# Two-half layout of the split weight tiles (`hi`/`lo`) filled by `split(..., gap=True)` in the fused layer

A Trainium2 kernel in Tile, reviewed for correctness before it was run.

## The reference

~~~python
import math
import jax, jax.numpy as jnp
from jax import lax
import numpy as np
D_MODEL = 1024
BATCH = 1
SEQ = 256
DEPTH = 1
GLA_HEADS = 4
GLA_DK = D_MODEL // 16
GLA_DV = D_MODEL // 8
GLA_LOWRANK = 16
GLA_TAU = 16.0
GLA_CHUNK = 64
MOBA_HEADS = 4
MOBA_DH = 128
MOBA_BLOCK = 256
MOBA_TOPK = 3
MOBA_QCHUNK = 32
NUM_BUCKETS = 32
MAX_DISTANCE = 128
MAX_EXACT = NUM_BUCKETS // 2
D_FF = 2816
FFN_RES = 0.5
EPS = 1e-6
N_MOD = 9
GLA_QK_W = GLA_HEADS * GLA_DK
GLA_V_W = GLA_HEADS * GLA_DV
MOBA_W = MOBA_HEADS * MOBA_DH
IN_SIZES = (GLA_QK_W, GLA_QK_W, GLA_V_W, GLA_LOWRANK, GLA_V_W, MOBA_W, MOBA_W, MOBA_W, D_MODEL, D_MODEL)
IN_WIDTH = sum(IN_SIZES)
kernel_name = "hybrid_gla_moba_macaron_adaln"
def rmsnorm(x, g):
    xf = x.astype(jnp.float32)
    y = xf * lax.rsqrt(jnp.mean(xf * xf, axis=-1, keepdims=True) + EPS) * g.astype(jnp.float32)
    return y.astype(x.dtype)
def modulate(x, shift, scale):
    return x * (1.0 + scale[:, None, :]) + shift[:, None, :]
def swiglu(x, w_gate, w_up, w_down):
    return (jax.nn.silu(x @ w_gate) * (x @ w_up)) @ w_down
def rel_bucket(dist):
    n = jnp.maximum(dist, 0)
    nf = jnp.maximum(n, 1).astype(jnp.float32)
    large = MAX_EXACT + (jnp.log(nf / MAX_EXACT) / math.log(MAX_DISTANCE / MAX_EXACT)
                         * (NUM_BUCKETS - MAX_EXACT)).astype(jnp.int32)
    large = jnp.minimum(large, NUM_BUCKETS - 1)
    return jnp.where(n < MAX_EXACT, n, large)
def gla_chunked(q, k, v, log_a):
    B, H, S, dk = q.shape
    dv = v.shape[-1]
    nc = S // GLA_CHUNK
    def to_chunks(t):
        return jnp.moveaxis(t.astype(jnp.float32).reshape(B, H, nc, GLA_CHUNK, t.shape[-1]), 2, 0)
    causal = jnp.tril(jnp.ones((GLA_CHUNK, GLA_CHUNK), dtype=bool))
    def step(state, inp):
        qc, kc, vc, gc = inp
        b = jnp.cumsum(gc, axis=2)
        o_inter = jnp.einsum('bhcd,bhde->bhce', qc * jnp.exp(b), state)
        diff = b[:, :, :, None, :] - b[:, :, None, :, :]
        decay = jnp.exp(jnp.where(causal[:, :, None], diff, -jnp.inf))
        attn = jnp.einsum('bhid,bhijd,bhjd->bhij', qc, decay, kc)
        o = o_inter + jnp.einsum('bhij,bhje->bhie', attn, vc)
        b_last = b[:, :, -1:, :]
        state = (jnp.exp(b_last[:, :, 0, :])[..., None] * state
                 + jnp.einsum('bhcd,bhce->bhde', kc * jnp.exp(b_last - b), vc))
        return state, o
    state0 = jnp.zeros((B, H, dk, dv), jnp.float32)
    _, o = lax.scan(step, state0, (to_chunks(q), to_chunks(k), to_chunks(v), to_chunks(log_a)))
    return jnp.moveaxis(o, 0, 2).reshape(B, H, S, dv)
def moba_attention(q, k, v, rel_bias):
    B, H, S, dh = q.shape
    nb = -(-S // MOBA_BLOCK)
    s_pad = nb * MOBA_BLOCK
    pad = ((0, 0), (0, 0), (0, s_pad - S), (0, 0))
    q = q.astype(jnp.float32)
    k = jnp.pad(k.astype(jnp.float32), pad)
    v = jnp.pad(v.astype(jnp.float32), pad)
    k_blocks = k.reshape(B, H, nb, MOBA_BLOCK, dh)
    v_blocks = v.reshape(B, H, nb, MOBA_BLOCK, dh)
    k_mean = jnp.mean(k_blocks, axis=3)
    topk = min(MOBA_TOPK, nb)
    scale = dh ** -0.5
    head_ix = jnp.arange(H)[None, :, None, None, None]
    gather = jax.vmap(jax.vmap(lambda blocks, ix: blocks[ix]))
    def chunk(ci):
        start = ci * MOBA_QCHUNK
        q_c = lax.dynamic_slice_in_dim(q, start, MOBA_QCHUNK, axis=2)
        q_pos = start + jnp.arange(MOBA_QCHUNK)
        cur = start // MOBA_BLOCK
        gate = jnp.einsum('bhqd,bhnd->bhqn', q_c, k_mean)
        gate = jnp.where(jnp.arange(nb) < cur, gate, -jnp.inf)
        _, sel = lax.top_k(gate, topk)
        sel_valid = jnp.arange(topk) < cur
        k_sel = gather(k_blocks, sel)
        v_sel = gather(v_blocks, sel)
        sel_pos = sel[..., None] * MOBA_BLOCK + jnp.arange(MOBA_BLOCK)
        sel_bias = rel_bias[head_ix, rel_bucket(q_pos[:, None, None] - sel_pos)]
        s_sel = jnp.einsum('bhqd,bhqrkd->bhqrk', q_c, k_sel) * scale + sel_bias
        s_sel = jnp.where(sel_valid[:, None], s_sel, -jnp.inf)
        own_start = cur * MOBA_BLOCK
        k_own = lax.dynamic_slice_in_dim(k, own_start, MOBA_BLOCK, axis=2)
        v_own = lax.dynamic_slice_in_dim(v, own_start, MOBA_BLOCK, axis=2)
        rel = q_pos[:, None] - (own_start + jnp.arange(MOBA_BLOCK))[None, :]
        s_own = jnp.einsum('bhqd,bhkd->bhqk', q_c, k_own) * scale + rel_bias[:, rel_bucket(rel)]
        s_own = jnp.where(rel >= 0, s_own, -jnp.inf)
        n_sel = topk * MOBA_BLOCK
        logits = jnp.concatenate([s_sel.reshape(B, H, MOBA_QCHUNK, n_sel), s_own], axis=-1)
        p = jax.nn.softmax(logits, axis=-1)
        p_sel = p[..., :n_sel].reshape(B, H, MOBA_QCHUNK, topk, MOBA_BLOCK)
        p_own = p[..., n_sel:]
        return (jnp.einsum('bhqrk,bhqrkd->bhqd', p_sel, v_sel)
                + jnp.einsum('bhqk,bhkd->bhqd', p_own, v_own))
    out = lax.map(chunk, jnp.arange(S // MOBA_QCHUNK))
    return jnp.transpose(out, (1, 2, 0, 3, 4)).reshape(B, H, S, dh)
def token_mixing(u, w_in, w_gla_lr, b_gla_lr, gla_norm, rel_bias, w_br_gla, w_br_moba, w_out):
    B, S, _ = u.shape
    proj = u @ w_in
    offsets = np.cumsum(IN_SIZES)[:-1].tolist()
    gq, gk, gv, glr, gog, mq, mk, mv, ga, gb = jnp.split(proj, offsets, axis=-1)
    def heads(t, n):
        return t.reshape(B, S, n, -1).transpose(0, 2, 1, 3)
    log_a = jax.nn.log_sigmoid((glr @ w_gla_lr + b_gla_lr).astype(jnp.float32)) / GLA_TAU
    o_a = gla_chunked(heads(gq, GLA_HEADS) * (GLA_DK ** -0.5), heads(gk, GLA_HEADS),
                      heads(gv, GLA_HEADS), heads(log_a, GLA_HEADS))
    o_a = rmsnorm(o_a.transpose(0, 2, 1, 3), gla_norm)
    o_a = o_a * jax.nn.silu(gog.reshape(B, S, GLA_HEADS, GLA_DV).astype(jnp.float32))
    y_a = o_a.reshape(B, S, GLA_V_W).astype(u.dtype) @ w_br_gla
    o_b = moba_attention(heads(mq, MOBA_HEADS), heads(mk, MOBA_HEADS), heads(mv, MOBA_HEADS), rel_bias)
    y_b = o_b.transpose(0, 2, 1, 3).reshape(B, S, MOBA_W).astype(u.dtype) @ w_br_moba
    merged = jax.nn.sigmoid(ga) * y_a + jax.nn.sigmoid(gb) * y_b
    return merged @ w_out
def setup_inputs(seed: int = 0) -> dict:
    key = jax.random.key(seed)
    ks = jax.random.split(key, 24)
    L, D, F = DEPTH, D_MODEL, D_FF
    nrm = lambda k, shape, fan_in: jax.random.normal(k, shape, jnp.float32) * (fan_in ** -0.5)
    gain = lambda k, shape: 1.0 + 0.05 * jax.random.normal(k, shape, jnp.float32)
    return {
        "x": jax.random.normal(ks[0], (BATCH, SEQ, D), jnp.float32),
        "c": jax.random.normal(ks[1], (BATCH, D), jnp.float32),
        "w_ada": nrm(ks[2], (L, D, N_MOD * D), D) * 0.5,
        "b_ada": 0.01 * jax.random.normal(ks[3], (L, N_MOD * D), jnp.float32),
        "norm_ff1": gain(ks[4], (L, D)),
        "w_ff1_gate": nrm(ks[5], (L, D, F), D),
        "w_ff1_up": nrm(ks[6], (L, D, F), D),
        "w_ff1_down": nrm(ks[7], (L, F, D), F),
        "norm_mix": gain(ks[8], (L, D)),
        "w_in": nrm(ks[9], (L, D, IN_WIDTH), D),
        "w_gla_lr": nrm(ks[10], (L, GLA_LOWRANK, GLA_QK_W), GLA_LOWRANK),
        "b_gla_lr": 0.1 * jax.random.normal(ks[11], (L, GLA_QK_W), jnp.float32),
        "gla_norm": gain(ks[12], (L, GLA_DV)),
        "rel_bias": 0.5 * jax.random.normal(ks[13], (MOBA_HEADS, NUM_BUCKETS), jnp.float32),
        "w_br_gla": nrm(ks[14], (L, GLA_V_W, D), GLA_V_W),
        "w_br_moba": nrm(ks[15], (L, MOBA_W, D), MOBA_W),
        "w_out": nrm(ks[16], (L, D, D), D),
        "norm_ff2": gain(ks[17], (L, D)),
        "w_ff2_gate": nrm(ks[18], (L, D, F), D),
        "w_ff2_up": nrm(ks[19], (L, D, F), D),
        "w_ff2_down": nrm(ks[20], (L, F, D), F),
        "norm_final": gain(ks[21], (D,)),
    }
def reference(x, c, w_ada, b_ada, norm_ff1, w_ff1_gate, w_ff1_up, w_ff1_down, norm_mix, w_in,
              w_gla_lr, b_gla_lr, gla_norm, rel_bias, w_br_gla, w_br_moba, w_out, norm_ff2,
              w_ff2_gate, w_ff2_up, w_ff2_down, norm_final):
    h = x
    c_act = jax.nn.silu(c)
    for l in range(DEPTH):
        mod = c_act @ w_ada[l] + b_ada[l]
        sh1, sc1, g1, sh2, sc2, g2, sh3, sc3, g3 = jnp.split(mod, N_MOD, axis=-1)
        u = modulate(rmsnorm(h, norm_ff1[l]), sh1, sc1)
        h = h + FFN_RES * g1[:, None, :] * swiglu(u, w_ff1_gate[l], w_ff1_up[l], w_ff1_down[l])
        u = modulate(rmsnorm(h, norm_mix[l]), sh2, sc2)
        h = h + g2[:, None, :] * token_mixing(u, w_in[l], w_gla_lr[l], b_gla_lr[l], gla_norm[l], rel_bias,
                                              w_br_gla[l], w_br_moba[l], w_out[l])
        u = modulate(rmsnorm(h, norm_ff2[l]), sh3, sc3)
        h = h + FFN_RES * g3[:, None, :] * swiglu(u, w_ff2_gate[l], w_ff2_up[l], w_ff2_down[l])
    return rmsnorm(h, norm_final)
_drawn_inputs = setup_inputs
def setup_inputs(seed=0):
    import zlib
    import numpy as np
    out = dict(_drawn_inputs(seed))
    spreads = {}
    factors = {'b_ada': 6.799,
     'norm_ff1': 7.526,
     'norm_mix': 4.831,
     'b_gla_lr': 8.0,
     'gla_norm': 8.0,
     'rel_bias': 3.555,
     'norm_ff2': 7.758}
    for name, (base, spread) in spreads.items():
        noise = np.random.default_rng([zlib.crc32(name.encode()), seed]).standard_normal(out[name].shape)
        drawn = base * np.exp(spread * noise) if base else spread * noise
        out[name] = __import__('jax').numpy.asarray(drawn.astype(out[name].dtype))
    for name, factor in factors.items():
        out[name] = (out[name] * factor).astype(out[name].dtype)
    return out
~~~

## The kernel before

This version read memory that it had not written, or went out of bounds:

~~~text
RuntimeError: Attempt to read data for sbuf tensor hi_79_641 (id: 81) accessed memory that's partially uninitialized
~~~

Parts that the change does not touch are left out, as marked.

~~~python
import math
from contextlib import ExitStack
import numpy as np
import concourse.bass as bass
import concourse.tile as tile
from concourse import mybir
from concourse._compat import with_exitstack
F32 = mybir.dt.float32
F32R = mybir.dt.float32r
I32 = mybir.dt.int32
AF = mybir.ActivationFunctionType
ALU = mybir.AluOpType
P = 128
S = 256
D = 1024
F = 2816
KD = D // P
NF = F // P
LEAD = 8
NATIVE = 2
WARM = (1, 1)
LOADS = """a00 a01 l00 l01 a10 a11 l10 l11 a20 a21 l20 l21 a30 a31 l30 l31 a40 a41 l40 l41 a50 a51 l50 l51 a60
         a61 l60 l61 a70 a71 l70 l71"""
LEADING = """h00 m0 n0 u0 b c0 r00 v0 n1 h01 r01 h10 d10 d11 m1 u1 c1 r10 v1 n2 h11 r11 p0 x00 x01 h20 d20 d21 m2
         u2 c2 r20 v2 n3 h21 r21 p1 x10 x11 h30 d30 d31 m3 u3 c3 r30 v3 n4 h31 r31 p2 x20 x21 h40
         d40 d41 m4 u4 c4 r40 v4 n5 h41 r41 p3 x30 x31 h50 d50 d51 m5 u5 c5 r50 v5 n6 h51 r51 p4 x40
         x41 h60 d60 d61 m6 u6 c6 r60 v6 n7 h61 r61 p5 x50 x51 h70 d70 d71 m7 u7 c7 r70 v7 h71 r71
         p6 x60 x61 A A p7 x70 x71"""
LED = "g0 g0 g1 g0 g1 A g2 g4 g2 g3 g1 g2 g3 A g4 g3 g5 g6 g5 g7 g6 g4 g7 g6 g7 g5"
Q1_AT = (2, 4, 6, 7, 7, 10, 11, 11, 13, 16, 16, 17, 18, 22)
Q2_AT = (4, 9, 13)
Q3_AT = (1, 3, 14, 17)
SW = S + 2
UP = 320
SUM_AT = 4
SPREAD_AT = 6
RAW = 4
HL = 6
MID = 10
AHEAD = 30
NLEV = 7
AHEAD1 = 5
AHEAD2 = 4
AHEAD3 = 6
AHEAD4 = 5
MIX = """F lowrank F logits qk F logs F lparts F diag dset D0 M0 F D1 F L0 D2 M1 F X0 L1 K0 F Q M2 F K1 F D3
         L2 F M3 K2 F S0 X1 soft0 L3 F S1 exps0 K3 soft1 F div0 F exps1 Q div1 F F Q T0 F A0 ap0 Q
         T1 F A1 lin0 Q lin1 lg0 lg1 F Q sums F F ap1 F norm0 norm1 Q F"""
PLAN1 = """n1 n0 h1 n2 n3 h0 h2 l1 l0 n4 q1 h3 q0 h4 n5 n6 q3 n7 a0 a1 l2 q2 q4 h7 q5 h5 l3 q7 h6 a2 a3 a4 a5
         q6 a6 a7 l7 l5 l4 l6"""
PLAN2 = """n0 n1 h0 h1 n2 q2 q1 n3 q0 l1 n4 h4 h2 h3 l0 n5 q3 a0 a1 h5 l2 n6 n7 h6 a2 h7 a3 q5 q4 l3 a4 q6 a5
         q7 l5 l6 l4 a6 l7 a7"""
LAST = """n0 q0 n1 a0 n2 n3 q1 q2 a1 a2 q3 s1 s2 n4 a3 q4 n5 n6 s0 n7 q5 q6 q7 s3 a4 s6 a5 a6 s4 s5 s7 a7"""
MOD1 = "A A n0 h0 n1 h1 n2 l0 h2 l1 n3 h3 l2 n4 n5 l3 h4 l4 h5 n7 l5 n6 A h7 h6 l6 l7 A b"
MOD2 = "A A n0 n1 n2 s h0 l0 h1 l1 n3 h2 n4 h3 l2 h4 l3 n5 h5 l4 n6 h6 l5 n7 h7 l6 l7 A b"
START2 = "t i0 i1 i2 A o s0 s2 m0 g m1 g r0 r1 g"
GV = 528
EPS = 1e-6
NEG = -1e30
NREL = 384
MOBA_SCALE = 128 ** -0.5
GLA_SCALE = 64 ** -0.5
ACCUM = [(j // 2, slice((j % 2) * S, (j % 2 + 1) * S)) for j in range(7)] + [(4, slice(0, S))]
C_BADA, C_N1, C_NM, C_N2, C_NF, C_C, C_GN = 0, 72, 80, 88, 96, 104, 112
N_COLS = 113
@with_exitstack
def hybrid_layer(ctx: ExitStack, tc: tile.TileContext, xT, cols, ident_d, tri_d, mask_d, onehot_d,
                 relT, wlr, ada, lead, gu1, dn1, win, gv, mv, gbr, wout, gu2, dn2, out):
    nc = tc.nc
    DEP = mybir.DependencyInfo(mybir.DependencyClass.NoSync, mybir.DependencyReason.DATA)
    cst = ctx.enter_context(tc.tile_pool(name="cst", bufs=1))
    wp = ctx.enter_context(tc.tile_pool(name="wp", bufs=1))
    wk = ctx.enter_context(tc.tile_pool(name="wk", bufs=1))
    dr = ctx.enter_context(tc.tile_pool(name="dr", bufs=1, space=bass.MemoryType.DRAM))
    pp = ctx.enter_context(tc.tile_pool(name="pp", bufs=1, space=bass.MemoryType.PSUM))
    def behind_of(x, other):
        if other is not None:
            tc.add_manual_dep(x.ins, other.ins.name, DEP, reason="order of issue")
        return x
    class InOrder:
        def __init__(self, engine):
            self.engine, self.last, self.on = engine, None, False
        def __getattr__(self, op):
            def call(*args, **kw):
                x = getattr(self.engine, op)(*args, **kw)
                if self.on:
                    behind_of(x, self.last)
                self.last = x if self.on else None
                return x
            return call
    vec, act, ten = InOrder(nc.vector), InOrder(nc.scalar), InOrder(nc.tensor)
    def in_order(on, *engines):
        for e in engines:
            e.on, e.last = on, None
    n_made = [0]
    def name(s):
        n_made[0] += 1
        return f"{s}_{n_made[0]}"
    def bank():
        return pp.tile([P, 512], F32, tag="b", name=name("b"), bufs=8)
    wk.tile([P, 48], F32, tag="off", name="off", bufs=1)
    def big():
        return wk.tile([P, KD, S], F32, tag="b8", name=name("b8"), bufs=2)
    def parts_tile():
        t = wk.tile([P, KD, 2, UP], F32R, tag="ub", name=name("ub"), bufs=1)
        return t[:, :, 0], t[:, :, 1]
    def mid(shape, dt=F32):
        return wk.tile(shape, dt, tag="s4", name=name("s4"), bufs=MID)
    def row(shape=(P, S), dt=F32, tag="r1", bufs=6):
        return wk.tile(list(shape), dt, tag=tag, name=name(tag), bufs=bufs)
    def blk(i):
        return slice(i * P, (i + 1) * P)
    IN_TURN = [k + 4 * i for k in range(4) for i in range(2)]
    def wblk(i):
        return slice(i * P + i // 4 * 32, (i + 1) * P + i // 4 * 32)
    def play(order, ops):
        for word in order.split():
            op = word.rstrip("0123456789")
            ops[op](*[int(x) for x in word[len(op):]])
    def raw_tile():
        return wp.tile([P, 4 * GV], F32, tag="raw", name=name("raw"), bufs=RAW)
    def load(src, width=2048, parts=1):
        t = raw_tile()
        for i in range(parts):
            sl = slice(i * width // parts, (i + 1) * width // parts)
            nc.sync.dma_start(t[:, sl], src[:, sl] if parts > 1 else src)
        return t
    def split(raw, lo, width=1024, later=False, gap=False):
        hi = wp.tile([P, 2 * GV], F32R, tag="hi", name=name("hi"), bufs=HL)
        low = wp.tile([P, 2 * GV], F32R, tag="lo", name=name("lo"), bufs=HL)
        src, to_hi, to_lo = raw[:, lo:lo + width], hi[:, :width], low[:, :width]
        if gap:
            src = src.rearrange("p (a b) -> p a b", a=2)
            to_hi, to_lo = (t.rearrange("p (a b) -> p a b", a=2)[:, :, :4 * P] for t in (hi, low))
        with tc.high_priority(AHEAD):
            act.activation(to_hi, src, AF.Copy)
        def rest():
            with tc.high_priority(AHEAD):
                vec.tensor_tensor(out=to_lo, in0=src, in1=to_hi, op=ALU.subtract)
        if later:
            return (hi, low), rest
        rest()
        return hi, low
    def split_rows(dst_hi, dst_lo, src):
        act.activation(dst_hi, src, AF.Copy)
        vec.tensor_tensor(out=dst_lo, in0=src, in1=dst_hi, op=ALU.subtract)
    opened, last_mm = {}, [None]
    def mm(out_ap, bank_t, lhsT, rhs, stop=False):
        first = id(bank_t) not in opened
        i = ten.matmul(out_ap, lhsT, rhs, start=first, stop=stop, skip_group_check=True)
        last_mm[0] = i
        if first:
            opened[id(bank_t)] = (i, bank_t)
        else:
            tc.add_manual_dep(i.ins, opened[id(bank_t)][0].ins.name, DEP, reason="the bank's first matmul")
        return i
    def mm3(out_ap, bank_t, w, wsl, a, stop=False):
        wh, wl = w
        ah, al = a
        mm(out_ap, bank_t, wh[:, wsl], ah)
        mm(out_ap, bank_t, wh[:, wsl], al)
        mm(out_ap, bank_t, wl[:, wsl], ah, stop=stop)
    class Stream:
        def __init__(self):
            self.todo, self.ready, self.raw = [], [], {}
        def add(self, key, src, which, width=D, parts=1):
            self.todo.append((key, src, which, width, parts))
        def unit(self, key, src, **kw):
            for i in range(2):
                self.add(key, src, i, **kw)
        def prepare(self):
            key, src, which, width, parts = self.todo.pop(0)
            if key not in self.raw:
                self.raw[key] = load(src, 2 * width, parts)
            self.ready.append(split(self.raw[key], which * width, width, gap=key[0] not in ("gv", "mv")))
        def ahead(self, n):
            while self.todo and len(self.ready) < n:
                self.prepare()
        def more(self):
            self.ahead(len(self.ready) + 1)
        def take(self):
            self.ahead(1)
            return self.ready.pop(0)
    stream = Stream()
    class Pipe:
        def __init__(self):
            self.due, self.todo, self.depth = None, [], AHEAD1
        def fetch(self):
            if self.due is not None:
                self.due()
            self.due = None
        def run(self, job):
            due = job()
            self.fetch()
            self.due = due
            stream.ahead(self.depth)
        def next(self):
            if self.todo:
                self.run(self.todo.pop(0))
    pipe = Pipe()
    colt = cst.tile([P, N_COLS], F32, name="colt")
    nc.sync.dma_start(colt, cols)
    h = big()
    for k in range(0, KD, 4):
        nc.sync.dma_start(h[:, k:k + 4, :S], xT[:, k:k + 4])
    ident = cst.tile([P, P], F32, name="ident")
    nc.scalar.dma_start(ident, ident_d)
    ones = cst.tile([P, 2], F32, name="ones")
    vec.memset(ones, 1.0)
    mhalf = cst.tile([P, 8], F32, name="mhalf")
    nc.gpsimd.memset(mhalf, -0.5)
    hsel = cst.tile([P, 2], F32, name="hsel")
    vec.memset(hsel, 0.0)
    vec.memset(hsel[0:64, 0:1], 1.0)
    vec.memset(hsel[64:128, 1:2], 1.0)
    in_order(True, vec, act, ten)
    csil = cst.tile([P, KD], F32, name="csil")
    act.activation(csil, colt[:, C_C:C_C + KD], AF.Silu)
    mods = cst.tile([P, 9, KD], F32, name="mods")
    gemv = cst.tile([P, 9, KD], F32, name="gemv")
    bada = cst.tile([P, 9, KD], F32, name="bada")
    vec.tensor_copy(bada, colt[:, C_BADA:C_BADA + 72].rearrange("p (a b) -> p a b", a=9))
    for s in (1, 4, 7):
        vec.tensor_scalar(bada[:, s, :], bada[:, s, :], 1.0, None, op0=ALU.add)
    warm_bank = bank()
    def warm(n):
        for _ in range(n):
            ten.matmul(warm_bank, ident, cact[:, :512], start=True, stop=True)
    sq = [mid([P, 4, S]), mid([P, 4, S])]
    def h_sq(i):
        act.activation(sq[i], h[:, 4 * i:4 * i + 4, :S], AF.Square)
        if i == 0:
            vec.tensor_tensor(out=sq[0][:, 0:2], in0=sq[0][:, 0:2], in1=sq[0][:, 2:4], op=ALU.add)
            vec.tensor_tensor(out=sq[0][:, 0], in0=sq[0][:, 0], in1=sq[0][:, 1], op=ALU.add)
    cact = cst.tile([P, D], F32, name="cact")
    for i in range(2):
        pc = bank()
        if i:
            h_sq(0)
        for j in range(4):
            ten.matmul(pc[:, blk(j)], csil[:, 4 * i + j:4 * i + j + 1].to_broadcast([P, P]), ident, start=True, stop=True)
        vec.tensor_copy(cact[:, i * 512:(i + 1) * 512], pc)
    def ada_dot(raw, lo, s, j):
        src = raw[:, lo:lo + D]
        vec.scalar_tensor_tensor(src, src, 1.0, cact, op0=ALU.mult, op1=ALU.mult, accum_out=gemv[:, s, j:j + 1])
    def ada_close(s, js):
        m, g = mods[:, s, js], gemv[:, s, js]
        vec.tensor_tensor(out=m, in0=g, in1=bada[:, s, js], op=ALU.add)
        if s in gains:
            vec.tensor_tensor(out=m, in0=m, in1=colt[:, gains[s] + js.start:gains[s] + js.stop], op=ALU.mult)
        elif s in (2, 8):
            vec.tensor_scalar(m, m, 0.5, None, op0=ALU.mult)
    gains = {1: C_N1, 4: C_NM, 7: C_N2}
    class AdaQueue:
        def __init__(self, slabs):
            self.todo = [(s, q) for s in slabs for q in range(KD // 2)]
        def step(self, n=1):
            for _ in range(n):
                if not self.todo:
                    return
                s, q = self.todo.pop(0)
                raw = load(ada[4 * s + q])
                ada_dot(raw, 0, s, 2 * q)
                ada_dot(raw, D, s, 2 * q + 1)
                if q == KD // 2 - 1:
                    ada_close(s, slice(0, KD))
    def rstd(ps, dim, n):
        ms = row((P, 8), tag="tiny", bufs=4)
        vec.tensor_scalar(ms[:, :n], ps[:, :n], 1.0 / dim, EPS, op0=ALU.mult, op1=ALU.add)
        rs = row((P, 8), tag="tiny", bufs=4)
        nc.gpsimd.tensor_tensor(out=rs[:, :n], in0=ms[:, :n], in1=mhalf[:, :n], op=ALU.pow)
        return rs
    def spread(rs, ts, behind=None):
        pb = bank()
        for i, t in enumerate(ts):
            behind = behind_of(ten.transpose(pb[:, blk(i)], rs[:, t:t + 1].to_broadcast([P, P]), ident), behind)
        return pb, behind
    class Rms:
        def __init__(self, added):
            self.squares, self.parts, self.added = {}, [], added
        def square(self, i, src):
            self.squares[i] = row(tag="sq", bufs=4)
            act.activation(self.squares[i], src, AF.Square)
        def add(self, i):
            if 0 < i < self.added:
                s = row(tag="sqs", bufs=2)
                vec.tensor_tensor(out=s, in0=self.parts[0], in1=self.squares[i], op=ALU.add)
                self.parts = [s]
            else:
                self.parts.append(self.squares[i])
        def sums(self):
            ps = bank()
            for part in self.parts:
                for t in range(2):
                    mm(ps[:, t:t + 1], ps, part[:, blk(t)], ones[:, 0:1], stop=(part is self.parts[-1]))
            self.rs = rstd(ps, D, 2)
        def spread(self):
            self.rb, _ = spread(self.rs, range(2))
            return self.rb
    def all_of(steps):
        for _ in steps:
            pass
    def gated(b, t):
        sg = row(tag="sg", bufs=3)
        act.activation(sg, b[:, 0:S], AF.Silu)
        yield
        m = row(tag="m", bufs=3)
        vec.tensor_tensor(out=m, in0=sg, in1=b[:, S:2 * S], op=ALU.mult)
        yield
        split_rows(t[:, 0, :], t[:, 1, :], m)
        yield
    class Hidden:
        def __init__(self):
            self.tiles, self.n = [], 0
        def place(self, i):
            while i // 2 >= len(self.tiles):
                self.tiles.append(mid([P, 2, 2, S], F32R))
            self.n = max(self.n, i + 1)
            return self.tiles[i // 2][:, i % 2]
        def add(self, b, i=None):
            return gated(b, self.place(self.n if i is None else i))
        def add_rows(self, m, i):
            t = self.place(i)
            split_rows(t[:, 0, :], t[:, 1, :], m)
    def one_by_one(b, base, w, u):
        for k in IN_TURN:
            mm3(b[:, base:base + S], b, w, wblk(k), (u[0][:, k, :S], u[1][:, k, :S]), stop=(k == KD - 1))
    def gate_up(hid, u):
        def run():
            b = bank()
            for c in range(2):
                one_by_one(b, c * S, stream.take(), u)
            return lambda: all_of(hid.add(b))
        return run
# ... lines 335 to 353 left out
    class Boundary:
# ... lines 355 to 395 left out
        def modulate(self, order):
# ... lines 397 to 402 left out
            def high(k):
                act.activation(self.uh[:, k, :S], n[k], AF.Identity, bias=mods[:, sh, k:k + 1])
            def low(k):
                vec.scalar_tensor_tensor(self.ul[:, k, :S], n[k], mods[:, sh, k:k + 1], self.uh[:, k, :S], op0=ALU.add,
                                         op1=ALU.subtract)
            play(order, {"n": times_rms, "h": high, "l": low, "A": stream.more, "s": silu_ahead,
                         "b": lambda: act.activation(self.rbs, self.rms.rb[:, :S], AF.Copy)})
            return self.uh, self.ul
# ... lines 411 to 533 left out
    mask = cst.tile([P, NLEV, 64], I32, name="mask")
    tri = cst.tile([P, 3, 512], F32R, name="tri")
    onehot = row((P, 512), tag="wide", bufs=2)[:32, :NREL]
    relt = cst.tile([32, 4], F32, name="relt")
    wlr_s = cst.tile([17, 256], F32, name="wlr_s")
    rrow = row((P, 512), tag="wide", bufs=2)[:4, :NREL]
    rdram = dr.tile([4, NREL], F32, name="rdram")
    bias = cst.tile([P, 4, S], F32, name="bias")
    glr = wk.tile([17, S], F32, name="glr")
    def mix_constants():
# ... lines 544 to 551 left out
        nc.gpsimd.dma_start(rdram, rrow)
        nc.gpsimd.dma_start(bias, bass.AP(tensor=rdram.tensor, offset=rdram[:, :].offset,
                                          ap=[[1, P], [NREL, 4], [1, S]]))
        vec.memset(glr, 1.0)
    slabs = AdaQueue((4, 3, 2, 5, 7, 6, 8))
# ... lines 557 to 800 left out
    ops = {"F": pipe.next, "Q": slabs.step, "lowrank": lowrank,
# ... lines 802 to 804 left out
           "S": pair_of(scores), "soft": softmax, "exps": exps, "div": divided, "T": pair_of(turn), "A": pair_of(attend),
           "ap": pair_of(lambda hd: attended_parts(hd, turned["o", hd])), "lin": pair_of(linear),
           "lg": pair_of(linear_gated), "sums": linear_sums, "norm": linear_norm}
    play(MIX, ops)
# ... lines 809 to 955 left out
_INS = ["xT", "cols", "ident", "tri", "mask", "onehot", "relT", "wlr", "ada", "lead", "gu1", "dn1", "win",
        "gv", "mv", "gbr", "wout", "gu2", "dn2"]
def kernel(**inputs):
# ... lines 959 to 965 left out
    for name in _INS:
        a = packed[name]
        arrays[f"in_{name}"] = a
        args.append(nc.dram_tensor(f"in_{name}", a.shape, _mybir.dt.from_np(a.dtype), kind="ExternalInput").ap())
    args.append(nc.dram_tensor("out_0", (P, KD, S), _mybir.dt.float32, kind="ExternalOutput").ap())
# ... lines 971 to 976 left out
~~~

## The change

The change sets where the two 512-column halves of a streamed weight row land inside the 1056-column high and low tiles. The matmuls pick weight blocks with `wblk`, which skips 32 columns after the fourth block, so the destination is now described directly as two runs of 512 elements whose starts are 544 apart. Both the rounding copy and the residual subtraction write through this pattern. Writers and readers should then agree on every column, and the read of unwritten bytes should go away.

~~~diff
--- before.py
+++ after.py
@@ -130,9 +130,10 @@
         low = wp.tile([P, 2 * GV], F32R, tag="lo", name=name("lo"), bufs=HL)
         src, to_hi, to_lo = raw[:, lo:lo + width], hi[:, :width], low[:, :width]
         if gap:
             src = src.rearrange("p (a b) -> p a b", a=2)
-            to_hi, to_lo = (t.rearrange("p (a b) -> p a b", a=2)[:, :, :4 * P] for t in (hi, low))
+            to_hi, to_lo = (bass.AP(tensor=t.tensor, offset=t.offset, ap=[t.ap[0], [4 * P + 32, 2], [1, 4 * P]])
+                            for t in (hi[:, :], low[:, :]))
         with tc.high_priority(AHEAD):
             act.activation(to_hi, src, AF.Copy)
         def rest():
             with tc.high_priority(AHEAD):
~~~

## The check

The check is the build for the chip, then a run in the instruction-level simulator with its race detector on. The run must end, and the outputs must be finite and agree with the reference within bounds. The ways it can end:

A. it passes
B. a data race: two accesses to the same memory (SBUF, PSUM or DRAM) that nothing orders, a PSUM bank conflict among them
C. a semaphore race: a wait that different increments can meet, or an increment or clear that is not ordered with a wait and can change what the wait sees
D. deadlock or hang: instructions wait on each other for ever, whether the build finds the cycle, the simulator stops, or the run times out
E. NaN or inf turns up in an output or on the way
F. wrong values: finite, but they differ from the reference by more than the check allows
G. a read of memory that was never written or still holds another tile's data, or an access out of bounds
H. the build refuses the kernel: no space, an operand or instruction that the hardware rules do not allow, or a check of the builder such as low-precision accumulation
I. the chip stops the program with an error

## The review, before the run

**Layout, worked out.** `hi` and `low` are `[P, 2 * GV]` with `GV = 528`, so each row has 1056 columns. `wblk(i)` is `slice(i * P + i // 4 * 32, ...)`. Blocks 0..3 read columns 0..511, block 4 reads 544..671, and block 7 reads 928..1055.

The old writer cut the row at 528 and wrote 0..511 and 528..1039. Columns 1040..1055 stayed unwritten while block 7 read them, which is the error reported. Blocks 4..6 would also have been shifted by 16 columns.

The new writer uses `[4 * P + 32, 2], [1, 4 * P]`: columns 0..511 and 544..1055. Every `wblk` slice is covered with the right block, and the last index, 544 + 511 = 1055, is the last column. Columns 512..543 stay unwritten, and no `wblk` slice touches them.

**Hand-built pattern.** `t.ap[0]` keeps the partition step and count of the full tile, and the later steps stay inside one row. That satisfies the Trainium skill's SBUF page (an operand's partitions come from dim 0 alone). `hi[:, :]` has offset 0 within the tile. The kernel already builds a pattern on a pool tile this way for `rdram`. The dtype comes from the F32R tile, so the matmul operands are still written as F32R.

**Shapes.** The source is `raw[:, lo:lo + width]` viewed as two halves. At width 1024 it is `[128, 2, 512]`, the same as the destination. The earlier version had the same destination shape and reached simulation, so no gapped stream has another width. `gv` and `mv` skip this path and keep `hi[:, :width]`.

**Ordering.** ScalarE writes `to_hi`. VectorE reads `src` and `to_hi` and writes `to_lo`. TensorE reads both tiles. The new pattern names the same tile through `t.tensor`, so Tile still sees write-to-read overlap and the slot releases of the `HL = 6` buffers. The generator is unpacked at once, so `rest` closes over finished patterns. No instruction, tag or buffer count changes, so slot pressure and order of issue are as in the version that built.

**Values.** The low part is still `src - to_hi`, column for column. `IN_TURN` is 0,4,1,5,2,6,3,7, so it ends at 7 and `stop=(k == KD - 1)` falls on the last block.

In `mm`, only the first matmul of a bank has `start`, and the others are put behind it by a manual dependency. The second half's first matmul finds its written-bits clear and overwrites, as the Trainium skill's PSUM page describes. For `gate_up`, each hidden-block column meets the matching `u[0][:, k, :S]`.

**Least trusted place.** Readers of gapped tiles in the omitted parts, among them the down projections, `win`, `gbr` and `wout`. The gap applies to every stream except `gv` and `mv`, so each of them must index with `wblk`. A leftover `blk(4)` would read 512..639 and hit the unwritten 512..543. Conversely, a direct `split` call without `gap` that was read through `wblk` would reach unwritten columns 1024..1055.

The named exemption of `gv` and `mv` suggests that the consumers were gone through one by one. Those two are also the only streams whose name or width points to another layout: 528 is 512 value columns plus 16 low-rank ones. The reported tile number, 79, fits the first stream tile after the leading section. That would mean the ungapped leading tiles were already read without trouble.

A second, smaller doubt is that the earlier run stopped near its start, so later phases have not been exercised with this layout.

**Other padding.** The visible reads and writes of the `UP = 320` operand tile use `:S` on both sides.

Chances: A 0.81, B 0.02, C 0.01, D 0.02, E 0.01, F 0.04, G 0.06, H 0.03, I 0.00.

Forecast: A

## The result

The version passed the check. It also gave the right result on a Trainium2 chip.

## Why

The change alters one expression, and the version before it stopped on a partly unwritten `hi` tile. The version after it passes the check, so the column layout decides the case.

**Writer and reader now use the same columns.** A row of `hi` or `low` is `2 * GV` = 1056 elements. The reader is `slice(i * P + i // 4 * 32, (i + 1) * P + i // 4 * 32)`. Blocks 0 to 3 take columns 0 to 511, and blocks 4 to 7 take 544 to 1055.

The old writer cut the row in two equal parts of 528 and filled 0 to 511 and 528 to 1039. Block 7 reads 928 to 1055, so its last 16 columns had never been written. That fits the error printed for the earlier version.

The new pattern `[4 * P + 32, 2], [1, 4 * P]` starts the second run at 544 and ends it at 1055. It fills exactly what `wblk` reads. Columns 512 to 543 stay unwritten, and the passing run shows that no reader reached them.

**The unwritten tail hid a second fault.** Under the old layout, block 4 would have been read from 544 while its data began at 528, a shift of 16 columns. Filling columns 1040 to 1055 with zeros would have stopped the complaint and left wrong weights in blocks 4 to 7 (not run). Moving the start of the run cures both.

**The hand-built pattern stays inside the tile.** `t.ap[0]` keeps the tile's own partition step, and both later steps remain within one row. The largest column is 544 + 511 = 1055, the last of the row, so there is no slack. A gap of 33 in the writer would run one element past the row. The Trainium skill's SBUF page says the chip then carries on in the same partition, into whatever is allocated next (not run).

**The order of the accesses is unchanged.** `act.activation(to_hi, src, AF.Copy)` writes the high part, and `vec.tensor_tensor(out=to_lo, in0=src, in1=to_hi, op=ALU.subtract)` reads it. The pattern is built with `tensor=t.tensor`, so it names the same tile that `wh[:, wsl]` reads later. The race detector was on and reported nothing, so the write through a hand-built pattern is still tied to its readers and to the reuse of the `HL = 6` slots.

**Shapes agree.** The source view is `[128, 2, 512]` at width 1024, and so is the destination. The same two steps describe `to_hi` and `to_lo`, so each residual lands in the same column as its high part. Different steps for the two would have paired high and low parts of different weights.

**Accumulation does not depend on the change.** In `mm`, `start=first` is true only for the first matmul of a bank. The others are placed behind it by `tc.add_manual_dep`. The second half of the bank finds its written-bits clear and overwrites.

**What the evidence does not settle.** Several readers of gapped tiles stand in the parts left out. The pass shows that together they read the right columns, but not by which lines. Nor does it show why a gap of 32 columns was chosen, or whether it gains any speed.

## On a chip

The version also gave the right result on a Trainium2 chip, so the pass carried over here. In general the simulator's NaN fill and uninitialised-read check would expose a gap column read by mistake, while nothing shown says that a chip would report such a read. The hand-built pattern steps partitions in dim 0 alone and keeps the later steps inside the row, as the rule cited in the review asks.

## The review in hindsight

The forecast was right. The deciding step was the column arithmetic: "The new writer uses `[4 * P + 32, 2], [1, 4 * P]`: columns 0..511 and 544..1055", set against the slices of `wblk`. The review also saw that the old layout held a shift of 16 columns behind the uninitialised read.

One supporting argument was weak. "The reported tile number, 79, fits the first stream tile after the leading section" was not counted out. `name` draws on one counter, `n_made`, shared by tiles of many kinds, and part of the code that draws on it is left out, so the number could not be placed. The conclusion that the ungapped leading tiles had already been read without trouble therefore had no support.

The reading of 528 as "512 value columns plus 16 low-rank ones" fits the sizes in the reference, but the printed kernel lines do not confirm it. Neither point was needed for the forecast. The review rightly named the readers in the omitted parts as the open risk.

## What to carry to other kernels

When a tile has a padded or gapped layout, write out the column ranges of the writer and of every reader as numbers, and compare the start of each run as well as the total length. An equal split of the padded row is not the same layout as data, gap, data. A read of a few unwritten columns at the end can be the visible edge of a shift that misplaces all the data before it, so mend the start of the run instead of filling the tail. For a hand-built pattern, check that the last index stays within the row and that only dim 0 steps partitions.
